# A change to a kernel

A Trainium2 kernel in raw Bass. Each change is traced through the code before it is run; then its result is given, and at the end why.

## The inputs

From the reference program:

~~~python
D_MODEL = 1024
BATCH = 1
SEQ = 1024
DEPTH = 1
CHUNK = 64
EPS = 1e-6
SSM_HEADS = 16
SSM_HEAD_DIM = 64
SSM_WIDTH = SSM_HEADS * SSM_HEAD_DIM
SSM_GROUPS = 2
D_STATE = 128
SSM_CONV = 4
XBC_WIDTH = SSM_WIDTH + 2 * SSM_GROUPS * D_STATE
ATTN_HEADS = 16
KV_HEADS = 4
HEAD_DIM = 64
ATTN_WIDTH = ATTN_HEADS * HEAD_DIM
KV_WIDTH = KV_HEADS * HEAD_DIM
WINDOW = 128
WINDOW_CHUNKS = WINDOW // CHUNK
ROPE_DIMS = HEAD_DIM // 4
ROPE_THETA = 500000.0
MIX_WIDTH = SSM_WIDTH + ATTN_WIDTH
IN_WIDTH = SSM_WIDTH + XBC_WIDTH + SSM_HEADS + ATTN_WIDTH + 2 * KV_WIDTH
D_FF = 2816
FFN_CONV = 3
kernel_name = 'hymba_ssd_swa_sink_convglu_block'
_drawn_inputs = setup_inputs
def setup_inputs(seed: int = 0) -> dict:
    key = jax.random.key(seed)
    ks = jax.random.split(key, 20)
    f32 = jnp.float32
    x = jax.random.normal(ks[0], (BATCH, SEQ, D_MODEL), f32)
    offset = jax.random.randint(ks[1], (BATCH, 1), 0, 1024) * CHUNK
    positions = (offset + jnp.arange(SEQ)[None, :]).astype(jnp.int32)
    norm_mix = 1.0 + 0.02 * jax.random.normal(ks[2], (DEPTH, D_MODEL), f32)
    w_in = jax.random.normal(ks[3], (DEPTH, D_MODEL, IN_WIDTH), f32) * D_MODEL ** -0.5
    conv_w = jax.random.normal(ks[4], (DEPTH, SSM_CONV, XBC_WIDTH), f32) * SSM_CONV ** -0.5
    conv_b = 0.02 * jax.random.normal(ks[5], (DEPTH, XBC_WIDTH), f32)
    dt0 = jnp.exp(jax.random.uniform(ks[6], (DEPTH, SSM_HEADS), f32, np.log(1e-3), np.log(1e-1)))
    dt_bias = dt0 + jnp.log(-jnp.expm1(-dt0))
    a_log = jnp.log(jax.random.uniform(ks[7], (DEPTH, SSM_HEADS), f32, 1.0, 16.0))
    d_skip = 1.0 + 0.1 * jax.random.normal(ks[8], (DEPTH, SSM_HEADS), f32)
    ssm_norm = 1.0 + 0.02 * jax.random.normal(ks[9], (DEPTH, SSM_WIDTH), f32)
    q_norm = 1.0 + 0.02 * jax.random.normal(ks[10], (DEPTH, HEAD_DIM), f32)
    k_norm = 1.0 + 0.02 * jax.random.normal(ks[11], (DEPTH, HEAD_DIM), f32)
    sinks = 0.5 * jax.random.normal(ks[12], (DEPTH, ATTN_HEADS), f32)
    w_out = jax.random.normal(ks[13], (DEPTH, MIX_WIDTH, D_MODEL), f32) * MIX_WIDTH ** -0.5
    norm_ffn = 1.0 + 0.02 * jax.random.normal(ks[14], (DEPTH, D_MODEL), f32)
    w_ffn_in = jax.random.normal(ks[15], (DEPTH, D_MODEL, 2 * D_FF), f32) * D_MODEL ** -0.5
    ffn_conv_w = jax.random.normal(ks[16], (DEPTH, FFN_CONV, D_FF), f32) * FFN_CONV ** -0.5
    ffn_conv_b = 0.02 * jax.random.normal(ks[17], (DEPTH, D_FF), f32)
    w_ffn_out = jax.random.normal(ks[18], (DEPTH, D_FF, D_MODEL), f32) * D_FF ** -0.5
    return {'x': x, 'positions': positions, 'norm_mix': norm_mix, 'w_in': w_in,
            'conv_w': conv_w, 'conv_b': conv_b, 'dt_bias': dt_bias, 'a_log': a_log,
            'd_skip': d_skip, 'ssm_norm': ssm_norm, 'q_norm': q_norm, 'k_norm': k_norm,
            'sinks': sinks, 'w_out': w_out, 'norm_ffn': norm_ffn, 'w_ffn_in': w_ffn_in,
            'ffn_conv_w': ffn_conv_w, 'ffn_conv_b': ffn_conv_b, 'w_ffn_out': w_ffn_out}
def setup_inputs(seed=0):
    import zlib
    import numpy as np
    out = dict(_drawn_inputs(seed))
    spreads = {}
    factors = {'norm_mix': 2.829,
     'conv_b': 2.997,
     'ssm_norm': 4.523,
     'q_norm': 8.0,
     'k_norm': 8.0,
     'sinks': 8.0,
     'norm_ffn': 4.507,
     'ffn_conv_b': 6.382,
     'd_skip': 40.526}
    for name, (base, spread) in spreads.items():
        noise = np.random.default_rng([zlib.crc32(name.encode()), seed]).standard_normal(out[name].shape)
        drawn = base * np.exp(spread * noise) if base else spread * noise
        out[name] = __import__('jax').numpy.asarray(drawn.astype(out[name].dtype))
    for name, factor in factors.items():
        out[name] = (out[name] * factor).astype(out[name].dtype)
    return out
~~~

## The kernel

This version passes the check below. Parts that the changes do not touch are left out, as marked.

~~~python
from contextlib import ExitStack
import numpy as np
import concourse.bass as bass
from concourse import mybir
F32 = mybir.dt.float32
F32R = mybir.dt.float32r
I32 = mybir.dt.int32
ACT = mybir.ActivationFunctionType
ALU = mybir.AluOpType
AX = mybir.AxisListType
ds = bass.ds
P = 128
L = 1024
D = 1024
NT = L // P
NK = D // P
HALF = 512
EPS = 1e-6
SSM_H, SSM_P, SSM_G, STATE, SSM_CONV = 16, 64, 2, 128, 4
SSM_W = SSM_H * SSM_P
# ... lines 21 to 23 left out
Q_H, KV_H, HD = 16, 4, 64
QK_H = Q_H + KV_H
CHUNK = 64
ROPE = HD // 4
RH = ROPE // 2
# ... lines 29 to 35 left out
KV_W = KV_H * HD
IN_W = KV0 + 2 * KV_W
MIX_W = SSM_W + Q_H * HD
NM = MIX_W // P
# ... lines 40 to 46 left out
PC_MIX, PC_FFN, PC_SSM, PC_CW = 0, NK, 2 * NK, 3 * NK
# ... lines 48 to 55 left out
    def sb(self, name, shape, dt=F32):
        return self.ctx.enter_context(self.nc.sbuf_tensor(f"{self.stage}_{name}", shape, dt))
    def ps(self, name, shape):
        return self.ctx.enter_context(self.nc.psum_tensor(f"{self.stage}_{name}", shape, F32))
    def sem(self, name):
        self.sems.append(self.nc.alloc_semaphore(f"{self.stage}_{name}"))
        return self.sems[-1]
    def clear(self):
        self.nc.clear_and_free_semaphores(self.sems)
        self.nc.all_engine_barrier()
class Chain:
    def __init__(self, eng, sem, per=0):
        self.eng, self.sem, self.per, self.base, self.n = eng, sem, per, 0, 0
    def turn(self, i):
        self.base, self.n = i * self.per, 0
    def link(self, ins):
        ins.then_inc(self.sem, 1)
        self.n += 1
        self.eng.wait_ge(self.sem, self.base + self.n)
    def close(self):
        assert self.n == self.per, (self.n, self.per)
def spread(ap, n):
    return ap.unsqueeze(2).to_broadcast([ap.shape[0], ap.shape[1], n])
def repeat(ap, n):
    return ap.unsqueeze(1).to_broadcast([ap.shape[0], n, ap.shape[1]])
def constants(nc, keep, a):
    K = {}
# ... lines 83 to 86 left out
    K["pc1"] = keep.sb("pc1", [P, PC1])
# ... lines 88 to 91 left out
    K["gq"] = keep.sb("gq", [P, HD])
    K["gk"] = keep.sb("gk", [P, HD])
    K["sink"] = keep.sb("sink", [P, 2, KV_H])
    K["nsink"] = keep.sb("nsink", [P, 2, KV_H])
    K["sin"] = keep.sb("sin", [P, NT, RH])
    K["cos"] = keep.sb("cos", [P, NT, RH])
# ... lines 98 to 109 left out
        loads = []
# ... lines 111 to 120 left out
        for name, src in (("dtb", "dt_bias"), ("alog", "a_log"), ("dskip", "d_skip"), ("gq", "q_norm"), ("gk", "k_norm")):
# ... lines 122 to 159 left out
                nc.vector.tensor_copy(K["pc1"][:, :], psT[:, 0:PC1]).then_inc(columns, 1)
# ... lines 161 to 189 left out
def norm_stage(nc, name, src, gain, K, x_sb, hT):
    with ExitStack() as ctx:
        r = Room(nc, ctx, name)
        junk = r.sb("junk", [P, D])
        ssq, rstd, power = r.sb("ssq", [P, NT]), r.sb("rstd", [P, NT]), r.sb("power", [P, 1])
        xn = r.sb("xn", [P, 2, D])
        full = r.sb("full", [P, 2, NK, P])
        psT = r.ps("psT", [P, 2, NK, P])
        x_in = [r.sem(f"x_in{t}") for t in range(NT)]
        squared, meaned, rstd_ready = r.sem("squared"), r.sem("meaned"), r.sem("rstd_ready")
        scaled, turned, gained = r.sem("scaled"), r.sem("turned"), r.sem("gained")
        hi_done, lo_done, set_power = r.sem("hi_done"), r.sem("lo_done"), r.sem("set_power")
        with nc.Block() as block:
# ... lines 203 to 230 left out
            def _(dve):
                def scale(t):
# ... lines 233 to 244 left out
                    nc.vector.tensor_tensor(full[:, t % 2], psT[:, t % 2], spread(K["pc1"][:, gain:gain + NK], P), ALU.mult).then_inc(gained, 1)
                    dve.wait_ge(gained, t + 1)
                    dve.wait_ge(hi_done, t + 1)
                    nc.vector.tensor_tensor(hT["lo"][:, :, t * P:(t + 1) * P], full[:, t % 2],
                                            hT["hi"][:, :, t * P:(t + 1) * P].bitcast(F32), ALU.subtract).then_inc(lo_done, 1)
# ... lines 250 to 259 left out
def product(nc, out, w, h, first, last):
    for n, (a, b) in enumerate(PASSES):
        ins = nc.tensor.matmul(out, w[a], h[b], start=first and n == 0, stop=last and n == len(PASSES) - 1)
    return ins
def xbc_stage(nc, a, K, hT, xbcT, S):
    w_in = a["w_in"].rearrange("o (k p) c -> p (o k) c", p=P)
    with ExitStack() as ctx:
        r = Room(nc, ctx, "xbc")
        raw = r.sb("raw", [P, 2, NK, P])
        w = {part: r.sb(f"w_{part}", [P, 2, NK, P], F32R) for part in ("hi", "lo")}
        wdt_raw = r.sb("wdt_raw", [P, NK, SSM_H])
        wdt = {part: r.sb(f"wdt_{part}", [P, NK, SSM_H], F32R) for part in ("hi", "lo")}
# ... lines 272 to 282 left out
        w_hi, w_lo, mm, evac = r.sem("w_hi"), r.sem("w_lo"), r.sem("mm"), r.sem("evac")
# ... lines 284 to 291 left out
        with nc.Block() as block:
# ... lines 293 to 295 left out
                def body(i, first, last):
                    for u in range(2):
                        b = i * 2 + u
                        if not first:
                            sp.wait_ge(w_hi, b - 1)
                            sp.wait_ge(w_lo, b - 1)
                        sp.dma_start(raw[:, u], w_in[:, :, ds(b * P + XBC0, P)]).then_inc(raw_in[u], 16)
                turns(sp, body)
            @block.scalar
            def _(act):
                def split(i, u, early):
                    b = i * 2 + u
                    act.wait_ge(raw_in[u], i * 16 + 16)
                    if not early:
                        act.wait_ge(mm, b - 1)
                    nc.scalar.activation(w["hi"][:, u], raw[:, u], ACT.Copy).then_inc(w_hi, 1)
# ... lines 312 to 346 left out
            def _(dve):
                c = Chain(dve, conv_step, 2 * SSM_CONV - 2)
                def split(i, u, early):
                    b = i * 2 + u
                    if not early:
                        dve.wait_ge(mm, b - 1)
                    dve.wait_ge(w_hi, b + 1)
                    nc.vector.tensor_tensor(w["lo"][:, u], raw[:, u], w["hi"][:, u].bitcast(F32), ALU.subtract).then_inc(w_lo, 1)
                def body(i, first, last):
                    c.turn(i)
                    for u in range(2):
# ... lines 358 to 366 left out
                        c.link(nc.vector.tensor_scalar(conv[:, :], pre[:, SSM_CONV - 1:], tap(SSM_CONV - 1), K["pc1"][:, ds(b + PC_CB, 1)], ALU.mult, ALU.add))
                        for j in range(SSM_CONV - 2, -1, -1):
                            ins = nc.vector.scalar_tensor_tensor(conv[:, :], pre[:, j:j + L], tap(j), conv[:, :], ALU.mult, ALU.add)
# ... lines 370 to 376 left out
                nc.vector.tensor_tensor(wdt["lo"][:, :, :], wdt_raw[:, :, :], wdt["hi"][:, :, :].bitcast(F32), ALU.subtract).then_inc(dt_lo, 1)
# ... lines 378 to 395 left out
                nc.vector.tensor_scalar(S["dA"][:, :, :], t1[:, :, :], -1.0, None, ALU.mult).then_inc(da_ready, 1)
# ... lines 397 to 406 left out
            def _(pe):
                def body(i, first, last):
                    for u in range(2):
                        b = i * 2 + u
                        pe.wait_ge(w_lo, b + 1)
                        if not first:
                            pe.wait_ge(evac, b - 1)
                        for half in range(2):
                            for k in range(NK):
                                ins = product(nc, ps[:, u, half], {p: w[p][:, u, k, :] for p in w},
                                              {p: hT[p][:, k, half * HALF:(half + 1) * HALF] for p in w}, k == 0, k == NK - 1)
                        ins.then_inc(mm, 1)
                pe.wait_ge(dt_lo, 1)
                for t in range(NT):
                    for k in range(NK):
                        ins = product(nc, ps_dt[:, t, :], {p: hT[p][:, k, t * P:(t + 1) * P] for p in w},
                                      {p: wdt[p][:, k, :] for p in w}, k == 0, k == NK - 1)
                ins.then_inc(dt_mm, 1)
                turns(pe, body)
                pe.wait_ge(da_ready, 1)
# ... lines 427 to 432 stand in the diff
    xbc_v = xbcT.rearrange("(b p) l -> p b l", p=P)
    NX = SSM_W // P
    HS = 4
    NS = SSM_H // HS
    with ExitStack() as ctx:
        r = Room(nc, ctx, "scan")
        raw = r.sb("raw", [P, NK, PB])
        w = {part: r.sb(f"w_{part}", [P, 2, NK, PB], F32R) for part in ("hi", "lo")}
# ... lines 441 to 454 left out
        raw_in, w_hi, w_lo = r.sem("raw_in"), r.sem("w_hi"), r.sem("w_lo")
# ... lines 456 to 475 left out
        with nc.Block() as block:
            @block.sync
            def _(sp):
                def weights(n, first, col):
                    if not first:
                        sp.wait_ge(w_hi, n)
                        sp.wait_ge(w_lo, n)
                    sp.dma_start(raw[:, :, :], w_in[:, :, ds(col, PB)]).then_inc(raw_in, 16)
                def tile(j, u, first):
                    if not first:
                        sp.wait_ge(off_mm, j * 2 + u - 1)
                    sp.dma_start(xc[:, u], xbc_v[:, :, ds((j * 2 + u) * P, P)]).then_inc(xc_in[u], 16)
                def body(j, first):
                    tile(j, 0, first)
                    weights(j * 2 + 2, False, j * PB + Z0)
                    tile(j, 1, first)
                    weights(j * 2 + 3, False, j * PB + Q0)
# ... lines 493 to 496 left out
            def _(act):
                def split(n, u, first=False):
                    act.wait_ge(raw_in, n * 16 + 16)
                    if not first:
                        act.wait_ge(unit_mm, (n - 1) * NU)
                    nc.scalar.activation(w["hi"][:, u], raw[:, :, :], ACT.Copy).then_inc(w_hi, 1)
# ... lines 503 to 523 left out
                def body(j, first, last):
                    tile(j * 2, first)
                    split(j * 2 + 3, 1)
                    evacuate(j * 2 + 2, 0, ACT.Silu, j * PB, j * 16 + 16)
                    tile(j * 2 + 1, False)
                    if not last:
                        split(j * 2 + 4, 0)
                    evacuate(j * 2 + 3, 1, ACT.Copy, j * PB + SSM_W, j * 16 + 16)
# ... lines 532 to 563 left out
                def body(j, first):
                    for u in range(2):
                        tile(j * 2 + u, u, first and u == 0)
# ... lines 567 to 570 left out
            def _(dve):
                def split(n, u, first=False):
                    dve.wait_ge(w_hi, n + 1)
                    if not first:
                        dve.wait_ge(unit_mm, (n - 1) * NU)
                    nc.vector.tensor_tensor(w["lo"][:, u], raw[:, :, :], w["hi"][:, u].bitcast(F32), ALU.subtract).then_inc(w_lo, 1)
                def before(t, first):
                    for s in range(NS):
# ... lines 579 to 581 left out
                        for h in range(HS):
                            head = HS * s + h
                            ins = nc.vector.scalar_tensor_tensor(W[:, head, :], decays[s][:, h, :], S["nacs"][:, ds(t, 1), head],
# ... lines 585 to 606 left out
                def body(j, first, last):
                    for u in range(2):
                        t = j * 2 + u
                        before(t, first and u == 0)
                        if not (last and u == 1):
                            split(j * 2 + 3 + u, 1 - u)
                        after(t, u, first and u == 0, None if first else j * 16)
# ... lines 614 to 623 left out
            def _(pe):
                def project(n, u, first=False):
                    pe.wait_ge(w_lo, n + 1)
                    for t in range(NT):
                        m = t // 2
                        if t % 2 == 0 and not (first and m < 2):
                            pe.wait_ge(unit_evac, n * NU + m - 1)
                        for k in range(NK):
                            ins = product(nc, ps[:, m % 2, t % 2, :], {p: hT[p][:, k, t * P:(t + 1) * P] for p in w},
                                          {p: w[p][:, u, k, :] for p in w}, k == 0, k == NK - 1)
                        if t % 2:
                            ins.then_inc(unit_mm, 1)
# ... lines 636 to 678 left out
                def body(j, first):
                    for u in range(2):
                        t = j * 2 + u
                        before(t, u, first and u == 0, j * 16 + 16)
                        project(j * 2 + 2 + u, u)
                        after(t, u, first and u == 0)
                project(0, 0, True)
# ... lines 686 to 700 stand in the diff
        yz, x_io = r.sb("yz", [P, 2, D]), r.sb("x_io", [P, D])
        kd = r.sb("kd", [P, KV_H, 2, HD])
        qT = r.sb("qT", [P, 2, NQB, CHUNK])
        kT = r.sb("kT", [P, KV_H, 3, CHUNK])
        prob, probT = r.sb("prob", [P, 2, ROWS, P]), r.sb("probT", [P, 2, ROWS, P])
        full = r.sb("full", [P, NK, P])
        rope = r.sb("rope", [P, 4, QK_H, RH])
        qk_ms, qk_rs = r.sb("qk_ms", [P, QK_H]), r.sb("qk_rs", [P, QK_H])
        y_ms, y_rs = r.sb("y_ms", [P, 1]), r.sb("y_rs", [P, 1])
        power, eps = r.sb("power", [P, QK_H]), r.sb("eps", [P, QK_H])
        top, ntop, sink_arg = (r.sb(n, [P, 2, ROWS]) for n in ("top", "ntop", "sink_arg"))
        sink_exp, row_sum, inv = (r.sb(n, [P, 2, ROWS]) for n in ("sink_exp", "row_sum", "inv"))
        ps_s = r.ps("ps_s", [P, ROWS, P])
# ... lines 714 to 720 stand in the diff
        x_out = r.sem("x_out")
        set_power = r.sem("set_power")
        qk_squared, qk_summed, qk_eps, qk_rs_ready = r.sem("qk_squared"), r.sem("qk_summed"), r.sem("qk_eps"), r.sem("qk_rs_ready")
        qk_step, qk_read, qn_done, kd_done = r.sem("qk_step"), r.sem("qk_read"), r.sem("qn_done"), r.sem("kd_done")
        q_turned, k_turned, qT_done, kT_moved, kT_done = (r.sem(n) for n in ("q_turned", "k_turned", "qT_done", "kT_moved", "kT_done"))
        s_mm, top_step, ntop_done, exp_done = r.sem("s_mm"), r.sem("top_step"), r.sem("ntop_done"), r.sem("exp_done")
        inv_step, prob_done, prob_turned, probT_done, pv_mm = (r.sem(n) for n in ("inv_step", "prob_done", "prob_turned", "probT_done", "pv_mm"))
        at_hi, at_lo = r.sem("at_hi"), r.sem("at_lo")
        gated, y_squared, y_eps, y_rs_ready, y_scaled = (r.sem(n) for n in ("gated", "y_squared", "y_eps", "y_rs_ready", "y_scaled"))
# ... lines 730 to 735 stand in the diff
            with eng.Fori(1, NT - 1) as t:
                body(t, False, False)
            body(NT - 1, False, True)
# ... lines 739 to 784 stand in the diff
                        nc.scalar.activation(prob[:, u, n, 0:keys], ps_s[:, n, 0:keys], ACT.Exp, bias=ntop[:, u, n:n + 1], scale=SCALE,
                                             accum_out=row_sum[:, u, n:n + 1])
                    nc.scalar.activation(sink_exp[:, u], sink_arg[:, u], ACT.Exp).then_inc(exp_done, 1)
                def copy_probT(t, u, keys):
# ... lines 789 to 812 stand in the diff
                        act.wait_ge(out_mm, t * 2)
# ... lines 814 to 826 stand in the diff
                    nc.gpsimd.tensor_tensor(qk_rs[:, :], qk_rs[:, :], power[:, :], ALU.pow).then_inc(qk_rs_ready, 1)
                    pool.wait_ge(y_in_, t * 16 + 16)
                    pool.wait_ge(z_in, t * 16 + 16)
                    nc.gpsimd.tensor_tensor(yt, yt, zt, ALU.mult).then_inc(gated, 1)
                    pool.wait_ge(y_squared, t + 1)
# ... lines 832 to 852 stand in the diff
                    tc.link(nc.vector.scalar_tensor_tensor(ntop[:, u], top[:, u], -SCALE, flat(K["nsink"][:, :, :]), ALU.mult, ALU.min))
                    nc.vector.tensor_tensor(sink_arg[:, u], flat(K["sink"][:, :, :]), ntop[:, u], ALU.add).then_inc(ntop_done, 1)
                def probs(t, u, keys):
                    dve.wait_ge(exp_done, t * 2 + u + 1)
                    ic.link(nc.vector.tensor_tensor(inv[:, u], row_sum[:, u], sink_exp[:, u], ALU.add))
                    ic.link(nc.vector.reciprocal(inv[:, u], inv[:, u]))
# ... lines 859 to 925 stand in the diff
                        pe.wait_ge(kT_done, t + 1)
                        if not first:
                            pe.wait_ge(exp_done, t * 2)
                    else:
                        pe.wait_ge(exp_done, t * 2 + 1)
                    for c in range(2):
                        rows = slice(c * HD, (c + 1) * HD)
                        for j in range(KV_H):
# ... lines 934 to 937 left out
                            n = CHUNK if first and not u else P
                            ins = nc.tensor.matmul(ps_s[:, c * KV_H + j, 0:n], qT[rows, u, 2 * j:2 * j + 2, :].rearrange("p a b -> p (a b)"), keys, start=True, stop=True)
                    ins.then_inc(s_mm, 1)
                def turn_probs(t, u, first):
# ... lines 942 to 947 stand in the diff
                    ins.then_inc(prob_turned, 1)
                def values(t, u, first):
                    pe.wait_ge(probT_done, t * 2 + u + 1)
                    if u:
                        pe.wait_ge(v_own_in, t * 16 + 16)
                        v = v_own[:, :]
                    else:
                        pe.wait_ge(v_own2_in, t * 16 + 16)
                        if not first:
                            pe.wait_ge(v_before_in, t * 16)
                        v = v_mixed[0:CHUNK if first else P, :]
                    n = v.shape[0]
                    for c in range(2):
                        for j in range(KV_H):
                            ins = nc.tensor.matmul(ps_a[c * HD:(c + 1) * HD, 2 * j:2 * j + 2, u, :], v[:, j * HD:(j + 1) * HD],
                                                   probT[0:n, u, c * KV_H + j, :], start=True, stop=True)
                    ins.then_inc(pv_mm, 1)
# ... lines 965 to 971 stand in the diff
                    pe.wait_ge(kd_done, t + 1)
                    if not first:
                        pe.wait_ge(at_lo, t)
                    for j in range(KV_H):
# ... lines 976 to 998 stand in the diff
    LEAD = FFN_CONV - 1
    NPART = 2 * GF
    NOUT = 2 * NT
    with ExitStack() as ctx:
        r = Room(nc, ctx, "ffn")
        raw = r.sb("raw", [P, 2, NK, P])
        w = {part: r.sb(f"w_{part}", [P, NPART, NK, P], F32R) for part in ("hi", "lo")}
        down_raw = r.sb("down_raw", [P, GF, D])
        down = {part: r.sb(f"down_{part}", [P, GF, D], F32R) for part in ("hi", "lo")}
        pre = r.sb("pre", [P, LEAD + L])
        conv = r.sb("conv", [P, L])
        hid = {part: r.sb(f"hid_{part}", [P, GF, L], F32R) for part in ("hi", "lo")}
# ... lines 1011 to 1014 left out
        w_hi, w_lo, down_hi, down_lo = r.sem("w_hi"), r.sem("w_lo"), r.sem("down_hi"), r.sem("down_lo")
        in_mm, evac, conv_step, conv_done, silu = r.sem("in_mm"), r.sem("evac"), r.sem("conv_step"), r.sem("conv_done"), r.sem("silu")
        hid_done, hid_hi, hid_lo = r.sem("hid_done"), r.sem("hid_hi"), r.sem("hid_lo")
        out_mm, added, x_out = r.sem("out_mm"), r.sem("added"), r.sem("x_out")
# ... lines 1019 to 1023 left out
        with nc.Block() as block:
            @block.sync
            def _(sp):
                def body(g, first, last):
                    for q in range(NPART):
                        if not (first and q < 2):
                            sp.wait_ge(w_hi, g * NPART + q - 1)
                            sp.wait_ge(w_lo, g * NPART + q - 1)
                        col = g * (GF * P) + (q // 2) * P + (q % 2) * D_FF
                        sp.dma_start(raw[:, q % 2], w_in[:, :, ds(col, P)]).then_inc(raw_in[q % 2], 16)
                        if q == 1:
                            if not first:
                                sp.wait_ge(down_lo, g)
                            sp.dma_start(down_raw[:, :, :], w_down[:, ds(g * GF, GF), :]).then_inc(down_in, 16)
# ... lines 1038 to 1041 left out
                sp.wait_ge(x_out, 16 * NT)
            @block.scalar
            def _(act):
                def split(g, q, first):
                    act.wait_ge(raw_in[q % 2], g * 32 + 16 * (q // 2) + 16)
                    if not first:
                        act.wait_ge(in_mm, (g - 1) * NPART + q + 1)
                    nc.scalar.activation(w["hi"][:, q], raw[:, q % 2], ACT.Copy).then_inc(w_hi, 1)
                def body(g, first, last):
                    for c in range(GF):
# ... lines 1052 to 1059 left out
                        nc.scalar.activation(pre[:, LEAD:], ps_in[:, 0].rearrange("p a b -> p (a b)"), ACT.Copy).then_inc(evac, 1)
                        if c == 1:
                            act.wait_ge(down_in, g * 16 + 16)
                            if not first:
                                act.wait_ge(out_mm, g * NOUT)
# ... lines 1065 to 1078 left out
            def _(dve):
                cc = Chain(dve, conv_step, GF * (FFN_CONV - 1))
                def split(g, q, first):
                    dve.wait_ge(w_hi, g * NPART + q + 1)
                    nc.vector.tensor_tensor(w["lo"][:, q], raw[:, q % 2], w["hi"][:, q].bitcast(F32), ALU.subtract).then_inc(w_lo, 1)
                def add(g, n):
                    dve.wait_ge(out_mm, g * NOUT + n + 1)
                    part = x_sb[:, n // 2, (n % 2) * HALF:(n % 2 + 1) * HALF]
# ... lines 1087 to 1104 left out
                            nc.vector.tensor_tensor(down["lo"][:, :, :], down_raw[:, :, :], down["hi"][:, :, :].bitcast(F32), ALU.subtract).then_inc(down_lo, 1)
# ... lines 1106 to 1112 left out
                        nc.vector.tensor_tensor(hid["lo"][:, c], conv[:, :], hid["hi"][:, c].bitcast(F32), ALU.subtract).then_inc(hid_lo, 1)
# ... lines 1114 to 1121 left out
            def _(pe):
                def body(g, first, last):
# ... lines 1124 to 1135 left out
                    for n in range(NOUT):
                        t, half = n // 2, n % 2
# ... lines 1138 to 1146 left out
def build(nc, a, out):
    xbcT = nc.dram_tensor("xbcT_scratch", [XBC_W, L], F32, kind="Internal").ap()
    proj = nc.dram_tensor("proj_scratch", [L, SSM_W + QK_H * HD + KV_W], F32, kind="Internal").ap()
    y = nc.dram_tensor("y_scratch", [L, SSM_W], F32, kind="Internal").ap()
    x_new = nc.dram_tensor("x_new_scratch", [L, D], F32, kind="Internal").ap()
    with ExitStack() as ctx:
        keep = Room(nc, ctx, "keep")
        K = constants(nc, keep, a)
        with ExitStack() as first:
            r = Room(nc, first, "in")
            S = {n: r.sb(n, [P, NT, SSM_H]) for n in ("dt", "dA", "nacs", "eacs", "cdec", "wend")}
            hT = {part: r.sb(f"hT_{part}", [P, NK, L], F32R) for part in ("hi", "lo")}
            with nc.sbuf_tensor("x_sb", [P, NT, D], F32) as x_sb:
# ... lines 1160 to 1165 left out
            hT = {part: r.sb(f"hT_{part}", [P, NK, L], F32R) for part in ("hi", "lo")}
# ... lines 1167 to 1184 left out
~~~

## The check

Each version is built for the chip and then run in the instruction-level simulator with its race detector on. The run must end, and the outputs must be finite and agree with the reference within bounds. A version can fail by a data race, a semaphore race, a deadlock, NaN or inf, wrong values, a read of memory that it has not written, or a refusal by the build. The simulator fills memory that was never written with NaN and refuses most reads of bytes that still belong to an earlier tile.

## Change 1, to the kernel above

~~~diff
--- before.py
+++ after.py
@@ -427,6 +427,7 @@
                 dA = S["dA"][:, :, :].rearrange("p t h -> p (t h)")
                 nc.tensor.matmul(ps_sum[:, 0], K["tri"][:, :], dA, start=True, stop=True)
                 nc.tensor.matmul(ps_sum[:, 1], K["ones"][:, :], dA, start=True, stop=True).then_inc(sums, 1)
+        r.clear()
 def scan_stage(nc, a, K, hT, xbcT, S, proj, y_out):
     w_in = a["w_in"].rearrange("o (k p) c -> p (o k) c", p=P)
     proj_v = proj.rearrange("(t p) c -> p t c", p=P)
@@ -686,15 +687,20 @@
                 project(1, 1)
                 pe.wait_ge(state_faded, 1)
                 turns(pe, body)
+        r.clear()
 def mix_stage(nc, a, K, proj, y_in, x_new):
     w_out = a["w_out"].rearrange("o (m p) c -> p (o m) c", p=P)
     x = a["x"].rearrange("o t d -> (o t) d")
     NQB = Q_H * HD // P
     QW, QKW = Q_H * HD, QK_H * HD
     ROWS = 2 * KV_H
+    NW = 8
+    WB = NM * 2 // NW
     with ExitStack() as ctx:
         r = Room(nc, ctx, "mix")
-        w = {part: r.sb(f"w_{part}", [P, NM, D], F32R) for part in ("hi", "lo")}
+        with nc.sbuf_tensor("mix_w_raw", [P, NM, D], F32) as w_raw:
+            pass
+        w = {part: r.sb(f"w_{part}", [P, NM, D], F32R) for part in ("lo", "hi")}
         mix = {part: r.sb(f"mix_{part}", [P, NM, P], F32R) for part in ("hi", "lo")}
         qk, qn = r.sb("qk", [P, QK_H, HD]), r.sb("qn", [P, QK_H, HD])
         v_own, v_mixed = r.sb("v_own", [P, KV_W]), r.sb("v_mixed", [P, KV_W])
@@ -714,7 +720,7 @@
         ps_t = r.ps("ps_t", [P, ROWS, P])
         ps_a = r.ps("ps_a", [P, NQB, 2, CHUNK])
         ps_o = r.ps("ps_o", [P, 2, HALF])
-        w_in = [r.sem(f"w_in{u}") for u in range(2)]
+        w_in = [r.sem(f"w_in{n}") for n in range(NW)]
         w_hi, w_lo = r.sem("w_hi"), r.sem("w_lo")
         qk_in, z_in, y_in_, x_in = r.sem("qk_in"), r.sem("z_in"), r.sem("y_in"), r.sem("x_in")
         v_own_in, v_own2_in, v_before_in = r.sem("v_own_in"), r.sem("v_own2_in"), r.sem("v_before_in")
@@ -730,6 +736,13 @@
         y_turned, gained, y_hi, y_lo = (r.sem(n) for n in ("y_turned", "gained", "y_hi", "y_lo"))
         out_mm, out_added = r.sem("out_mm"), r.sem("out_added")
         yt, zt = yz[:, 0], yz[:, 1]
+        def piece(n):
+            half, part = n // (NW // 2), n // (NW // 4) % 2
+            row = (1 - part) * NK + n % (NW // 4) * WB
+            return slice(row, row + WB), slice(half * HALF, (half + 1) * HALF)
+        w_part = lambda which, n: w[which][:, piece(n)[0], piece(n)[1]]
+        w_raw_part = lambda n: w_raw[:, piece(n)[0], piece(n)[1]]
+        w_out_part = lambda n: w_out[:, piece(n)[0], piece(n)[1]]
         flat = lambda ap: ap.rearrange("p a b -> p (a b)")
         def tiles(eng, body):
             body(0, True, False)
@@ -739,46 +752,61 @@
         with nc.Block() as block:
             @block.sync
             def _(sp):
-                for m in range(NM):
-                    if m >= 2:
-                        sp.wait_ge(w_hi, m - 1)
-                        sp.wait_ge(w_lo, m - 1)
-                    sp.dma_start(yz[:, m % 2], w_out[:, m, :]).then_inc(w_in[m % 2], 16)
-                    if m == 1:
-                        sp.dma_start(qk[:, :, :], proj[0:P, SSM_W:SSM_W + QKW].rearrange("t (h d) -> t h d", d=HD)).then_inc(qk_in, 16)
-                        sp.dma_start(x_io[:, :], x[0:P, :]).then_inc(x_in, 16)
-                        sp.dma_start(v_own[:, :], proj[0:P, SSM_W + QKW:]).then_inc(v_own_in, 16)
-                        sp.dma_start(v_mixed[0:CHUNK, :], proj[0:CHUNK, SSM_W + QKW:]).then_inc(v_own2_in, 16)
-                sp.wait_ge(w_hi, NM)
-                sp.wait_ge(w_lo, NM)
-                sp.dma_start(yt, y_in[0:P, :]).then_inc(y_in_, 16)
-                sp.dma_start(zt, proj[0:P, 0:SSM_W]).then_inc(z_in, 16)
+                qk_cols = slice(SSM_W, SSM_W + QKW)
+                v_cols = slice(SSM_W + QKW, SSM_W + QKW + KV_W)
+                def load_qk(t):
+                    sp.dma_start(qk[:, :, :], proj[ds(t * P, P), qk_cols].rearrange("t (h d) -> t h d", d=HD)).then_inc(qk_in, 16)
+                def load_yz(t):
+                    sp.dma_start(yt, y_in[ds(t * P, P), :]).then_inc(y_in_, 16)
+                    sp.dma_start(zt, proj[ds(t * P, P), 0:SSM_W]).then_inc(z_in, 16)
                 def store(t):
                     sp.wait_ge(out_added, t * 2 + 2)
                     sp.dma_start(x_new[ds(t * P, P), :], x_io[:, :]).then_inc(x_out, 16)
                     sp.wait_ge(x_out, t * 16 + 16)
-                def body(t, first, last):
-                    if not last:
-                        sp.wait_ge(qk_read, t + 1)
-                        sp.dma_start(qk[:, :, :], proj[ds(t * P + P, P), SSM_W:SSM_W + QKW].rearrange("t (h d) -> t h d", d=HD)).then_inc(qk_in, 16)
-                    if not first:
-                        store(t - 1)
-                        sp.dma_start(x_io[:, :], x[ds(t * P, P), :]).then_inc(x_in, 16)
-                    if not last:
+                def body(t, stores, loads_qk, loads):
+                    if stores:
+                        store(t - 2)
+                        sp.dma_start(x_io[:, :], x[ds((t - 1) * P, P), :]).then_inc(x_in, 16)
+                    if loads:
+                        sp.wait_ge(y_turned, t + 1)
+                        load_yz(t + 1)
+                    if loads_qk:
+                        sp.wait_ge(qk_read, t + 2)
+                        load_qk(t + 2)
+                    if loads:
                         sp.wait_ge(pv_mm, t * 2 + 2)
-                        sp.dma_start(v_own[:, :], proj[ds(t * P + P, P), SSM_W + QKW:]).then_inc(v_own_in, 16)
-                        sp.dma_start(v_mixed[0:CHUNK, :], proj[ds(t * P + P, CHUNK), SSM_W + QKW:]).then_inc(v_own2_in, 16)
-                        sp.dma_start(v_mixed[CHUNK:, :], proj[ds(t * P + CHUNK, CHUNK), SSM_W + QKW:]).then_inc(v_before_in, 16)
-                        sp.wait_ge(y_turned, t + 1)
-                        sp.dma_start(yt, y_in[ds(t * P + P, P), :]).then_inc(y_in_, 16)
-                        sp.dma_start(zt, proj[ds(t * P + P, P), 0:SSM_W]).then_inc(z_in, 16)
-                tiles(sp, body)
+                        sp.dma_start(v_own[:, :], proj[ds(t * P + P, P), v_cols]).then_inc(v_own_in, 16)
+                        sp.dma_start(v_mixed[0:CHUNK, :], proj[ds(t * P + P, CHUNK), v_cols]).then_inc(v_own2_in, 16)
+                        sp.dma_start(v_mixed[CHUNK:, :], proj[ds(t * P + CHUNK, CHUNK), v_cols]).then_inc(v_before_in, 16)
+                load_qk(0)
+                load_yz(0)
+                sp.dma_start(v_own[:, :], proj[0:P, v_cols]).then_inc(v_own_in, 16)
+                sp.dma_start(v_mixed[0:CHUNK, :], proj[0:CHUNK, v_cols]).then_inc(v_own2_in, 16)
+                for n in range(NW):
+                    sp.dma_start(w_raw_part(n), w_out_part(n)).then_inc(w_in[n], 16)
+                sp.dma_start(x_io[:, :], x[0:P, :]).then_inc(x_in, 16)
+                sp.wait_ge(qk_read, 1)
+                load_qk(1)
+                body(0, False, True, True)
+                body(1, False, True, True)
+                with sp.Fori(2, NT - 2) as t:
+                    body(t, True, True, True)
+                body(NT - 2, True, False, True)
+                body(NT - 1, True, False, False)
+                store(NT - 2)
+                sp.dma_start(x_io[:, :], x[(NT - 1) * P:, :]).then_inc(x_in, 16)
                 store(NT - 1)
             @block.scalar
             def _(act):
-                for m in range(NM):
-                    act.wait_ge(w_in[m % 2], 16 * (m // 2 + 1))
-                    nc.scalar.activation(w["hi"][:, m, :], yz[:, m % 2], ACT.Copy).then_inc(w_hi, 1)
+                def split(n):
+                    act.wait_ge(w_in[n], 16)
+                    nc.scalar.activation(w_part("hi", n), w_raw_part(n), ACT.Copy).then_inc(w_hi, 1)
+                def square_qk(t):
+                    act.wait_ge(qk_in, t * 16 + 16)
+                    nc.scalar.activation(qn[:, :, :], qk[:, :, :], ACT.Square, scale=HD ** -0.5).then_inc(qk_squared, 1)
+                def square_y(t):
+                    act.wait_ge(gated, t + 1)
+                    nc.scalar.activation(zt, yt, ACT.Square, scale=SSM_W ** -0.5, accum_out=y_ms[:, :]).then_inc(y_squared, 1)
                 def exps(t, u, keys):
                     act.wait_ge(ntop_done, t * 2 + u + 1)
                     for n in range(ROWS):
@@ -789,24 +817,21 @@
                     act.wait_ge(prob_turned, t * 2 + u + 1)
                     nc.scalar.activation(probT[0:keys, u], ps_t[0:keys], ACT.Copy).then_inc(probT_done, 1)
                 def body(t, first, last):
-                    act.wait_ge(qk_in, t * 16 + 16)
-                    if not first:
-                        act.wait_ge(q_turned, t)
-                        act.wait_ge(kd_done, t)
-                    nc.scalar.activation(qn[:, :, :], qk[:, :, :], ACT.Square, scale=HD ** -0.5).then_inc(qk_squared, 1)
-                    act.wait_ge(gated, t + 1)
-                    if not first:
-                        act.wait_ge(y_lo, t)
-                        act.wait_ge(y_hi, t)
-                    nc.scalar.activation(flat(full[:, :, :]), yt, ACT.Square, scale=SSM_W ** -0.5, accum_out=y_ms[:, :]).then_inc(y_squared, 1)
                     act.wait_ge(q_turned, t + 1)
                     if not first:
                         act.wait_ge(s_mm, t * 2)
                     nc.scalar.activation(qT[:, :, :, :].rearrange("p u b c -> p b u c"), ps_t[:, :, :].rearrange("p b (u c) -> p b u c", u=2), ACT.Copy).then_inc(qT_done, 1)
+                    if not last:
+                        act.wait_ge(kd_done, t + 1)
+                        square_qk(t + 1)
                     keys0 = CHUNK if first else P
                     exps(t, 0, keys0)
+                    if first:
+                        split(0)
+                    exps(t, 1, P)
                     copy_probT(t, 0, keys0)
-                    exps(t, 1, P)
+                    if not last:
+                        square_y(t + 1)
                     copy_probT(t, 1, P)
                     act.wait_ge(pv_mm, t * 2 + 2)
                     if not first:
@@ -814,13 +839,15 @@
                     nc.scalar.activation(mix["hi"][:, NK:, :], ps_a[:, :, :, :].rearrange("p a b c -> p a (b c)"), ACT.Copy).then_inc(at_hi, 1)
                     act.wait_ge(gained, t + 1)
                     nc.scalar.activation(mix["hi"][:, 0:NK, :], full[:, :, :], ACT.Copy).then_inc(y_hi, 1)
+                    if first:
+                        for n in range(1, NW):
+                            split(n)
+                square_qk(0)
+                square_y(0)
                 tiles(act, body)
             @block.gpsimd
             def _(pool):
-                nc.gpsimd.memset(eps[:, :], EPS).then_inc(set_power, 1)
-                nc.gpsimd.memset(power[:, :], -0.5).then_inc(set_power, 1)
-                pool.wait_ge(set_power, 2)
-                def body(t, first, last):
+                def prepare(t):
                     pool.wait_ge(qk_summed, t + 1)
                     nc.gpsimd.tensor_tensor(qk_rs[:, :], qk_ms[:, :], eps[:, :], ALU.add).then_inc(qk_eps, 1)
                     pool.wait_ge(qk_eps, t + 1)
@@ -832,21 +859,53 @@
                     nc.gpsimd.tensor_tensor(y_rs[:, :], y_ms[:, :], eps[:, 0:1], ALU.add).then_inc(y_eps, 1)
                     pool.wait_ge(y_eps, t + 1)
                     nc.gpsimd.tensor_tensor(y_rs[:, :], y_rs[:, :], power[:, 0:1], ALU.pow).then_inc(y_rs_ready, 1)
-                tiles(pool, body)
+                nc.gpsimd.memset(eps[:, :], EPS).then_inc(set_power, 1)
+                nc.gpsimd.memset(power[:, :], -0.5).then_inc(set_power, 1)
+                pool.wait_ge(set_power, 2)
+                prepare(0)
+                with pool.Fori(1, NT) as t:
+                    prepare(t)
             @block.vector
             def _(dve):
-                for m in range(NM):
-                    dve.wait_ge(w_hi, m + 1)
-                    nc.vector.tensor_tensor(w["lo"][:, m, :], yz[:, m % 2], w["hi"][:, m, :].bitcast(F32), ALU.subtract).then_inc(w_lo, 1)
+                qc = Chain(dve, qk_step, 2)
+                tc = Chain(dve, top_step, 4)
+                ic = Chain(dve, inv_step, 4)
+                def split(n):
+                    dve.wait_ge(w_hi, n + 1)
+                    nc.vector.tensor_tensor(w_part("lo", n), w_raw_part(n), w_part("hi", n).bitcast(F32), ALU.subtract).then_inc(w_lo, 1)
+                def sum_qk(t):
+                    dve.wait_ge(qk_squared, t + 1)
+                    nc.vector.tensor_reduce(qk_ms[:, :], qn[:, :, :], AX.X, ALU.add).then_inc(qk_summed, 1)
+                def scale_qk(t):
+                    qc.turn(t)
+                    dve.wait_ge(qk_rs_ready, t + 1)
+                    nc.vector.tensor_tensor(qn[:, :, :], qk[:, :, :], spread(qk_rs[:, :], HD), ALU.mult).then_inc(qk_read, 1)
+                    dve.wait_ge(qk_read, t + 1)
+                    nc.vector.tensor_tensor(qn[:, 0:Q_H, :], qn[:, 0:Q_H, :], repeat(K["gq"][:, :], Q_H), ALU.mult)
+                    qc.link(nc.vector.tensor_tensor(qn[:, Q_H:, :], qn[:, Q_H:, :], repeat(K["gk"][:, :], KV_H), ALU.mult))
+                def rotate_qk(t, first):
+                    cos, sin = (repeat(K[n][:, ds(t, 1), :].rearrange("p o f -> p (o f)"), QK_H) for n in ("cos", "sin"))
+                    x1, x2 = qn[:, :, 0:RH], qn[:, :, RH:ROPE]
+                    for n, (src, wave) in enumerate(((x1, cos), (x2, sin), (x2, cos), (x1, sin))):
+                        ins = nc.vector.tensor_tensor(rope[:, n], src, wave, ALU.mult)
+                    qc.link(ins)
+                    nc.vector.tensor_tensor(x1, rope[:, 0], rope[:, 1], ALU.subtract)
+                    nc.vector.tensor_tensor(x2, rope[:, 2], rope[:, 3], ALU.add).then_inc(qn_done, 1)
+                    qc.close()
+                    dve.wait_ge(qn_done, t + 1)
+                    if not first:
+                        dve.wait_ge(k_turned, t)
+                    k_heads = qn[:, Q_H:, :].unsqueeze(2).to_broadcast([P, KV_H, 2, HD])
+                    nc.vector.tensor_copy(kd[:, :, :, :], k_heads).then_inc(kd_done, 1)
+                def scale_y(t):
+                    dve.wait_ge(y_rs_ready, t + 1)
+                    nc.vector.tensor_scalar(yt, yt, y_rs[:, :], None, ALU.mult).then_inc(y_scaled, 1)
                 def add_out(t, half):
                     if half == 0:
                         dve.wait_ge(x_in, t * 16 + 16)
                     dve.wait_ge(out_mm, t * 2 + half + 1)
                     part = x_io[:, half * HALF:(half + 1) * HALF]
                     nc.vector.tensor_tensor(part, ps_o[:, half], part, ALU.add).then_inc(out_added, 1)
-                qc = Chain(dve, qk_step, 2)
-                tc = Chain(dve, top_step, 4)
-                ic = Chain(dve, inv_step, 4)
                 def tops(t, u, keys):
                     dve.wait_ge(s_mm, t * 2 + u + 1)
                     tc.link(nc.vector.tensor_reduce(top[:, u], ps_s[:, :, 0:keys], AX.X, ALU.max))
@@ -859,67 +918,62 @@
                     p = prob[:, u, :, 0:keys]
                     nc.vector.tensor_tensor(p, p, spread(inv[:, u], keys), ALU.mult).then_inc(prob_done, 1)
                 def body(t, first, last):
-                    qc.turn(t), tc.turn(t), ic.turn(t)
-                    dve.wait_ge(qk_squared, t + 1)
-                    nc.vector.tensor_reduce(qk_ms[:, :], qn[:, :, :], AX.X, ALU.add).then_inc(qk_summed, 1)
-                    dve.wait_ge(qk_rs_ready, t + 1)
-                    nc.vector.tensor_tensor(qn[:, :, :], qk[:, :, :], spread(qk_rs[:, :], HD), ALU.mult).then_inc(qk_read, 1)
-                    dve.wait_ge(qk_read, t + 1)
-                    nc.vector.tensor_tensor(qn[:, 0:Q_H, :], qn[:, 0:Q_H, :], repeat(K["gq"][:, :], Q_H), ALU.mult)
-                    qc.link(nc.vector.tensor_tensor(qn[:, Q_H:, :], qn[:, Q_H:, :], repeat(K["gk"][:, :], KV_H), ALU.mult))
-                    cos, sin = (repeat(K[n][:, ds(t, 1), :].rearrange("p o f -> p (o f)"), QK_H) for n in ("cos", "sin"))
-                    x1, x2 = qn[:, :, 0:RH], qn[:, :, RH:ROPE]
-                    for n, (src, wave) in enumerate(((x1, cos), (x2, sin), (x2, cos), (x1, sin))):
-                        ins = nc.vector.tensor_tensor(rope[:, n], src, wave, ALU.mult)
-                    qc.link(ins)
-                    nc.vector.tensor_tensor(x1, rope[:, 0], rope[:, 1], ALU.subtract)
-                    nc.vector.tensor_tensor(x2, rope[:, 2], rope[:, 3], ALU.add).then_inc(qn_done, 1)
-                    qc.close()
-                    dve.wait_ge(qn_done, t + 1)
-                    if not first:
-                        dve.wait_ge(k_turned, t)
-                    k_heads = qn[:, Q_H:, :].unsqueeze(2).to_broadcast([P, KV_H, 2, HD])
-                    nc.vector.tensor_copy(kd[:, :, :, :], k_heads).then_inc(kd_done, 1)
+                    tc.turn(t), ic.turn(t)
                     if not first:
                         dve.wait_ge(s_mm, t * 2)
                         nc.vector.tensor_copy(kT[:, :, 2, :], kT[:, :, 1, :]).then_inc(kT_moved, 1)
                         dve.wait_ge(kT_moved, t)
                     dve.wait_ge(k_turned, t + 1)
                     nc.vector.tensor_copy(kT[:, :, 0:2, :], ps_a[:, 0:KV_H]).then_inc(kT_done, 1)
-                    dve.wait_ge(y_rs_ready, t + 1)
-                    nc.vector.tensor_scalar(yt, yt, y_rs[:, :], None, ALU.mult).then_inc(y_scaled, 1)
+                    if not last:
+                        sum_qk(t + 1)
+                    dve.wait_ge(y_turned, t + 1)
+                    nc.vector.tensor_tensor(full[:, :, :], ps_t[:, :, :], spread(K["pc1"][:, PC_SSM:PC_SSM + NK], P), ALU.mult).then_inc(gained, 1)
                     keys0 = CHUNK if first else P
-                    if not first:
-                        add_out(t - 1, 0)
                     tops(t, 0, keys0)
                     probs(t, 0, keys0)
-                    if not first:
-                        add_out(t - 1, 1)
                     tops(t, 1, P)
+                    if not first:
+                        add_out(t - 1, 0)
+                    else:
+                        split(0)
+                    if not last:
+                        scale_qk(t + 1)
                     probs(t, 1, P)
+                    if not last:
+                        rotate_qk(t + 1, False)
+                        scale_y(t + 1)
                     tc.close(), ic.close()
                     dve.wait_ge(at_hi, t + 1)
                     nc.vector.tensor_tensor(mix["lo"][:, NK:, :], ps_a[:, :, :, :].rearrange("p a b c -> p a (b c)"),
                                             mix["hi"][:, NK:, :].bitcast(F32), ALU.subtract).then_inc(at_lo, 1)
-                    dve.wait_ge(y_turned, t + 1)
-                    nc.vector.tensor_tensor(full[:, :, :], ps_t[:, :, :], spread(K["pc1"][:, PC_SSM:PC_SSM + NK], P), ALU.mult).then_inc(gained, 1)
-                    dve.wait_ge(gained, t + 1)
                     dve.wait_ge(y_hi, t + 1)
                     nc.vector.tensor_tensor(mix["lo"][:, 0:NK, :], full[:, :, :], mix["hi"][:, 0:NK, :].bitcast(F32), ALU.subtract).then_inc(y_lo, 1)
+                    if not first:
+                        add_out(t - 1, 1)
+                    else:
+                        for n in range(1, NW):
+                            split(n)
+                sum_qk(0)
+                scale_qk(0)
+                rotate_qk(0, True)
+                scale_y(0)
                 tiles(dve, body)
                 for half in range(2):
                     add_out(NT - 1, half)
             @block.tensor
             def _(pe):
-                def project(t, half):
+                def project(t, half, part):
                     if half == 0:
-                        pe.wait_ge(at_lo, t + 1)
-                        pe.wait_ge(y_lo, t + 1)
-                        pe.wait_ge(w_lo, NM)
+                        pe.wait_ge(y_lo if part else at_lo, t + 1)
+                    pe.wait_ge(w_lo, (half * 2 + part + 1) * NW // 4)
                     cols = slice(half * HALF, (half + 1) * HALF)
-                    for n, m in enumerate([*range(NK, NM), *range(NK)]):
-                        ins = product(nc, ps_o[:, half], {p: mix[p][:, m, :] for p in w}, {p: w[p][:, m, cols] for p in w}, n == 0, n == NM - 1)
-                    ins.then_inc(out_mm, 1)
+                    for n in range(NK):
+                        m = n if part else NK + n
+                        ins = product(nc, ps_o[:, half], {p: mix[p][:, m, :] for p in w}, {p: w[p][:, m, cols] for p in w},
+                                      n == 0 and not part, n == NK - 1 and part == 1)
+                    if part:
+                        ins.then_inc(out_mm, 1)
                 def scores(t, u, first):
                     if u == 0:
                         pe.wait_ge(qT_done, t + 1)
@@ -942,6 +996,8 @@
                     pe.wait_ge(prob_done, t * 2 + u + 1)
                     if u:
                         pe.wait_ge(probT_done, t * 2 + 1)
+                    else:
+                        pe.wait_ge(gained, t + 1)
                     n = CHUNK if first and not u else P
                     for m in range(ROWS):
                         ins = nc.tensor.transpose(ps_t[0:n, m, :], prob[:, u, m, 0:n], K["ident"][:, :])
@@ -965,7 +1021,7 @@
                 def body(t, first, last):
                     pe.wait_ge(qn_done, t + 1)
                     if not first:
-                        pe.wait_ge(gained, t)
+                        pe.wait_ge(probT_done, t * 2)
                     for b in range(NQB):
                         ins = nc.tensor.transpose(ps_t[:, b, :], qn[:, 2 * b:2 * b + 2, :].rearrange("p a b -> p (a b)"), K["ident"][:, :])
                     ins.then_inc(q_turned, 1)
@@ -976,23 +1032,29 @@
                         ins = nc.tensor.transpose(ps_a[:, j].rearrange("p a b -> p (a b)"), kd[:, j].rearrange("p a b -> p (a b)"), K["ident"][:, :])
                     ins.then_inc(k_turned, 1)
                     if not first:
-                        project(t - 1, 0)
-                    scores(t, 0, first)
-                    if not first:
-                        project(t - 1, 1)
-                    turn_probs(t, 0, first)
-                    scores(t, 1, first)
-                    values(t, 0, first)
-                    turn_probs(t, 1, first)
-                    values(t, 1, first)
+                        project(t - 1, 0, 0)
                     pe.wait_ge(y_scaled, t + 1)
-                    pe.wait_ge(probT_done, t * 2 + 2)
+                    pe.wait_ge(qT_done, t + 1)
                     for b in range(NK):
                         ins = nc.tensor.transpose(ps_t[:, b, :], yt[:, b * P:(b + 1) * P], K["ident"][:, :])
                     ins.then_inc(y_turned, 1)
+                    scores(t, 0, first)
+                    if not first:
+                        project(t - 1, 0, 1)
+                    scores(t, 1, first)
+                    turn_probs(t, 0, first)
+                    if not first:
+                        project(t - 1, 1, 0)
+                    values(t, 0, first)
+                    turn_probs(t, 1, first)
+                    if not first:
+                        project(t - 1, 1, 1)
+                    values(t, 1, first)
                 tiles(pe, body)
                 for half in range(2):
-                    project(NT - 1, half)
+                    for part in range(2):
+                        project(NT - 1, half, part)
+        r.clear()
 def ffn_stage(nc, a, K, hT, x_sb, out):
     w_in = a["w_ffn_in"].rearrange("o (k p) c -> p (o k) c", p=P)
     w_down = a["w_ffn_out"].rearrange("o (f p) c -> p (o f) c", p=P)
~~~

### Trace

1. Hunks in order.
 - `r.clear()` is added at the ends of xbc, scan and mix.
 - `w_raw` [P,16,1024] is allocated and released, then `w` is allocated as lo, hi.
 - `w_in` becomes 8 semaphores, and `piece(n)` gives blocks of 4 rows × 512 columns.
 - SP: loads and stores are reordered; `x_io` now trails by one tile.
 - ACT: `split`, `square_qk(t+1)` and `square_y(t+1)`, the last writing `zt` instead of `full`.
 - Pool: `prepare(0)`, then `Fori(1, NT)`.
 - DVE: tile t+1's qk and y work moves into trip t; `full` is formed early; `add_out` and `split` move.
 - PE: `project` is cut in half × part; the y transposes come before scores; the `ps_t` waits change.

2. Who owns the `w_raw` bytes? The tensor is 64 KiB per partition and is released before `w["lo"]`, of equal size, is requested. On a stack-like allocator lo therefore lies exactly over raw. Piece n: DMA fills it, `act.wait_ge(w_in[n], 16)` precedes ACT's read, and `dve.wait_ge(w_hi, n + 1)` precedes the subtract that writes the result over its own raw input. This is a two-input fp32 `tensor_tensor` with identical addresses. The Trainium skill's VectorE page gives that op only 1× and 2×_1P, so the half-split port order that breaks overlapping operands does not arise. Peak space does not grow.

3. Do the pieces match `project`? WB = 16·2/8 = 4. n=0,1: half 0, rows 8–15; n=2,3: half 0, rows 0–7; n=4..7: the same for half 1. `project` waits w_lo ≥ 2, 4, 6, 8 for (0,0), (0,1), (1,0), (1,1), with part 0 using m = 8..15. These agree. DVE runs `split(0)` in trip 0 after `tops(0,1)`; ACT's `split(0)` stands after `exps(0,0)`, which needs only ntop_done 1. Splits 1–7 end trip 0 on both engines, before PE's first `project` in trip 1 can need them.

4. `ps_t` has four tenants per trip. q transposes wait `probT_done, t * 2`, the copy of u=1 in trip t−1. The y transposes wait `qT_done, t + 1`, ACT's read of q. `turn_probs(t,0)` waits the new `gained, t + 1`, DVE's read of y. `turn_probs(t,1)` waits `probT_done, t * 2 + 1`. Every reader is finished before the next PE write to these banks.

5. `ps_a`: k transposes wait `at_lo, t`; DVE's copy to kT precedes kT_done, which `scores(t,0)` awaits before `values` writes. ACT's hi read and DVE's lo read follow one another by `at_hi`. No two engines meet there.

6. `ps_o`: can `project(t-1,0,0)` overwrite data that `add_out(t-2,0)` still reads? That read sits in DVE trip t−1 ahead of the at_lo increment that PE awaits. For half 1, `add_out(t-2,1)` now comes after y_lo, so at_lo and y_lo do not cover it. But `project(t-1,1,0)` follows `turn_probs(t,0)`, which waits `prob_done, t * 2 + 1`, an increment of DVE trip t; ScalarE, VectorE and GpSimd queues are strict FIFO in the skill's PSUM page, so that read was ahead. Each half is one bank of its own, so a part-1 matmul without start continues its own group although other banks are used in between.

7. `mix`: ACT's writes in trip t wait `out_mm, t * 2`, that is `project(t-1,1,1)`, issued before `values(t,1)`. DVE's lo writes follow at_hi and y_hi. PE's reads of part 1 wait y_lo ≥ t. Closed.

8. `qn`, `qk`, `kd`: ACT's `square_qk(t+1)` overwrites qn after q_turned ≥ t+1 and kd_done ≥ t+1, both readers. `load_qk(t+2)` waits qk_read ≥ t+2; ACT's read precedes that through qk_squared, qk_summed, qk_rs_ready. `rotate_qk(t+1)` waits k_turned ≥ t+1 before writing kd. The qc chain has base 2t, turned inside `scale_qk`, with two links and a close in `rotate_qk`.

9. `yz`: `load_yz(t+1)` waits y_turned ≥ t+1. PE's read of yt is done, and ACT's write to zt precedes it through y_squared, y_rs_ready, y_scaled. `square_y` waits gated, so pool's read of zt is over. y_ms: gated(t+1) follows pool's read for t. y_rs: rewriting for t+1 needs the new load, hence `scale_y(t)` is over. At most one load per counter is in flight.

10. `full`: DVE writes it in trip t; ACT's read in t−1 was awaited as y_hi ≥ t. The removed wait on gained before the lo subtract is implied by y_hi, since ACT waits `gained, t + 1`.

11. Deadlock, trip 0. DVE `sum_qk(1)` needs `square_qk(1)`, which needs kd_done 1 and qk_in 32; SP loads qk 1 after qk_read 1 from the prologue. Pool `prepare(1)` gives qk_rs_ready 2 to `scale_qk(1)`, then needs yz 1, loaded after y_turned 1. `square_y(1)` waits for gated 2, then `copy_probT(0,1)` needs prob_done 2, which does not depend on it. `scale_y(1)` follows. No cycle.

12. Middle trip t=3: SP `body(3)` waits out_added ≥ 4 (DVE end of trip 2), stores tile 1, loads x tile 2; DVE trip 3's `add_out(2,0)` waits x_in 48, which is that load. Its out_mm 5 comes from `project(2,0,1)`, before `scores(3,1)`, and DVE asks for it after `tops(3,1)`. End: body(6) loads yz and v of tile 7, body(7) stores 5 and loads x 6, then store(6), load 7, store(7). Qk loads: 0, 1, then 2..7 from t=0..5. Counts agree.

13. The added clears follow each Block and end in `all_engine_barrier()`. In mix the last increments of the DMA counters are all consumed by waits, x_out included. Some xbc and scan lines that would show the same are left out.

14. No fault was found. The riskiest access is the in-place subtract over the released `w_raw` bytes, closed by `dve.wait_ge(w_hi, n + 1)` if the allocator gives lo those bytes; next is the moved `add_out(t-2,1)`, closed by `pe.wait_ge(prob_done, t * 2 + u + 1)`. The forecast is that the version passes.

Verdict before the run: it passes the check (chance of passing: 83 in 100).

### Result

The version failed with a data race.

~~~text
PsumBankConflict: PSUM bank conflict (core 0): PE WRITE(mix_ps_o) and the earlier DVE READ(mix_ps_o) both use PSUM bank 7, partitions 0-31, and nothing orders them: the earlier instruction is DVE instruction #574 and engine PE is only synchronized with DVE instructions through #573.
Prior Instruction I-4418 : DVE TensorTensor wait:S[mix_out_mm]>=14 out=[dt.float32@mix_x_io_set+512:[[1024, 128], [1, 512]]] in=[dt.float32@mix_ps_o_set+512:[[1024, 128], [1, 512]], dt.float32@mix_x_io_set+512:[[1024, 128], [1, 512]]] op=AluOpType.add  update:S[mix_out_added]++1
Current Instruction I-4959 :  PE Matmult wait:S[mix_w_lo]>=6 out=[dt.float32@mix_ps_o_set+512:[[1024, 128], [1, 512]]] in=[dt.float32r@mix_w_hi_set+8704:[[16384, 128], [1, 512]], dt.float32r@mix_mix_hi_set+1024:[[2048, 128], [1, 128]]] start_tensor_calc=True stop_tensor_calc=False tile_size=(128, 128) tile_position=(0, 0) 
~~~

## Trying a fix

PE writes bank 7 of `ps_o` while nothing orders DVE #574's read of it. That read waits `out_mm` >= 14, so it is `add_out(6, 1)`, since 6 * 2 + 1 + 1 = 14. The matmul, with start set and `w_lo` >= 6, is `project(7, 1, 0)` in the tail. DVE issues the read in trip 7 after the `y_lo` increment; PE's latest wait on DVE is `y_lo` >= 8, in `project(7, 0, 1)`, which reaches only #573. Moving `add_out(t - 1, 1)` behind `y_lo` set this off. Step 6 relied on `turn_probs(t, 0)`, which the tail lacks. PE needs `out_added` >= 14 before half 1 there. In the loop `prob_done` closes half 1, and `at_lo` closes half 0 everywhere, so the tail alone needs the wait.

~~~diff
--- before.py
+++ after.py
@@ -1053,4 +1053,6 @@
                 tiles(pe, body)
                 for half in range(2):
+                    if half:
+                        pe.wait_ge(out_added, NT * 2 - 2)
                     for part in range(2):
                         project(NT - 1, half, part)
~~~

The count 14 is reached when `add_out(6, 1)` completes, so its read of bank 7 is over before `project(7, 1, 0)` starts. That add needs only `out_mm` 14 and work PE has already issued, so no cycle forms. The uncounted increment by `add_out(7, 0)` follows the counted ones on DVE, as it does for SP's `store(6)`. The remaining risk is a fault in the later, partly unprinted ffn stage. Chance of passing: 90 in 100.

The patched version passed the check.

The run confirms that the wait for 14 cures the fault; the patched version was not run on a chip. Two phrases need correcting: `y_lo` is not PE's "latest wait on DVE", as the `w_lo` waits follow it, met since trip 0; and "only `out_mm` 14" omits ACT's `y_hi` and SP's `x_in`.

## Why change 1 failed

A wait orders only DVE work up to the increment it counts. Before the change, `add_out(t - 1, 1)` stood ahead of `tops(t, 1, P)`, so `at_lo` covered it, after the last trip too.

The Trainium skill's PSUM page makes a simultaneous TensorE write and VectorE read of one bank and quadrant a `PSUM_COLLISION`. On a chip, the matmuls of `project(7, 0, 1)` likely outlast the add: harm is possible, not certain.

The trace in hindsight. Step 6 went wrong. It closed half 1 with "`project(t-1,1,0)` follows `turn_probs(t,0)`, which waits `prob_done, t * 2 + 1`". That holds for t = 1 to 7 only, and the step never ran the calls after `tiles(pe, body)`. The last waits of that kind, in `turn_probs(7, 0)` and `turn_probs(7, 1)`, ask for `prob_done` 15 and 16, which DVE raises ahead of `add_out(6, 1)`.

The same step had already stated the deciding fact: `add_out` for half 1 "now comes after y_lo, so at_lo and y_lo do not cover it". Listing the waits after the loop, `at_lo` 8, `y_lo` 8 and `w_lo` 2 to 8, against the last DVE trip would have shown the gap that the patched version fills.

Step 12's "End" follows only SP's loads and stores, and step 14 repeated the loop's closing line for all cases.

To carry over. When a read of a reused buffer is ordered before the next write only by a wait in the next loop trip, check the writes that follow the last trip, where that wait does not exist.
